# A change to a kernel

A Trainium2 kernel in raw Bass. Each change is traced through the code before it is run; then its result is given, and at the end why.

## The inputs

From the reference program:

~~~python
D_MODEL = 1024
BATCH = 1
SEQ = 128
DEPTH = 2
DEC_BATCH = 1
DEC_SEQ = 256
PAST_LEN = 128
GRID_W = 64
N_MIXERS = 2
N_LAYERS_A = (DEPTH + 1) // 2
N_LAYERS_B = DEPTH // 2
CONV_W = 5
CHUNK = 64
E_A = 2 * D_MODEL
H_A = 4
DH_A = E_A // H_A
QKV_BLOCK = 4
E_B = 2 * D_MODEL
P_B = 64
H_B = E_B // P_B
G_B = 4
HG_B = H_B // G_B
D_STATE = 128
MOE_GROUPS = 4
MOE_EXPERTS = 4
TOP_K_E = 2
D_FF_E = 256
ALPHA = (2.0 * DEPTH) ** 0.25
BETA = (8.0 * DEPTH) ** -0.25
EPS = 1e-5
kernel_name = 'hybrid_mlstm_ssd_hmoe_diffusion_step'
~~~

The reference program's inputs, by name, type and shape:

~~~text
x_prompt: float32 [1, 128, 1024]
x_sample: float32 [1, 256, 1024]
state_mlstm_C: float32 [1, 1, 2, 4, 512, 512]
state_mlstm_n: float32 [1, 1, 2, 4, 512]
state_mlstm_m: float32 [1, 1, 2, 4]
state_ssd: float32 [1, 1, 2, 32, 64, 128]
c: float32 [1, 1024]
c_ctx: float32 [1024]
ada_w: float32 [2, 1024, 6144]
ada_b: float32 [2, 6144]
ln_w: float32 [2, 2, 1024]
ln_b: float32 [2, 2, 1024]
a_w_in: float32 [1, 1024, 4096]
a_conv_w: float32 [1, 5, 2048]
a_conv_b: float32 [1, 2048]
a_w_q: float32 [1, 512, 4, 4]
a_w_k: float32 [1, 512, 4, 4]
a_w_v: float32 [1, 512, 4, 4]
a_w_gates: float32 [1, 6144, 16]
a_b_gates: float32 [1, 16]
a_norm_w: float32 [1, 2048]
a_skip: float32 [1, 2048]
a_w_down: float32 [1, 2048, 1024]
b_w_in: float32 [1, 1024, 5184]
b_conv_w: float32 [1, 5, 3072]
b_conv_b: float32 [1, 3072]
b_dt_bias: float32 [1, 2, 32]
b_a_log: float32 [1, 2, 32]
b_d_skip: float32 [1, 32]
b_norm_w: float32 [1, 2048]
b_w_out: float32 [1, 2048, 1024]
moe_w_rg: float32 [2, 1024, 4]
moe_b_rg: float32 [2, 4]
moe_w_re: float32 [2, 4, 1024, 4]
moe_b_re: float32 [2, 4, 4]
moe_w_gate: float32 [2, 4, 4, 1024, 256]
moe_w_up: float32 [2, 4, 4, 1024, 256]
moe_w_down: float32 [2, 4, 4, 256, 1024]
~~~

## The kernel

This version passes the check below. Parts that the changes do not touch are left out, as marked.

~~~python
from contextlib import ExitStack
import concourse.bass as bass
from concourse import mybir
F32 = mybir.dt.float32
ALU = mybir.AluOpType
ACT = mybir.ActivationFunctionType
X = mybir.AxisListType.X
P = 128
TP, TS = 128, 256
T = TP + TS
NT = T // P
STREAMS = ((0, TP), (TP, T))
D = 1024
KD = D // P
E2 = 2048
KE = E2 // P
DEPTH = 2
ALPHA = (2.0 * DEPTH) ** 0.25
EPS = 1e-5
TAPS = 5
PAD = TAPS // 2
W_PAD = T + 4 * PAD
H = 4
DH = E2 // H
KH = DH // P
G = 4
HG = 8
PH = 64
GRID = 64
ROWS = TS // GRID
NG = 4
NE = 4
FF = 256
NEXP = NG * NE
BIG = 1e30
CH = 64
MAXQ = (2 * T + NG * NE * (CH - 1)) // CH
MAXP = (MAXQ + 1) // 2
MINP = T // CH
RING = 3
ARENA = 37120
SLAB = 2048
def program(nc, i_, o_):
    ctx = ExitStack()
    with ctx:
        def sb(name, cols, parts=P):
            return ctx.enter_context(nc.sbuf_tensor(name, [parts, cols], F32))
        sems = {}
        def sem(name):
            if name not in sems:
                sems[name] = ctx.enter_context(nc.semaphore(name))
            return sems[name]
        banks = [ctx.enter_context(nc.psum_tensor(f"bank{b}", [P, 512], F32)) for b in range(8)]
        SMALL = 16 * 24
        def v3(ap, n):
            return ap.rearrange("p (n c) -> p n c", n=n)
        def v4(ap, a, b):
            return ap.rearrange("p (a b c) -> p a b c", a=a, b=b)
        xT = v3(sb("xT", KD * T)[:, :], KD)
# ... lines 60 to 64 left out
        ident = sb("ident", P)
# ... lines 66 to 78 left out
        d_skip = sb("d_skip", KE)
        rank = sb("rank", 4)
        before = sb("before", P)
        chunk_no = sb("chunk_no", 2 * MAXP, 1)
        slots = ctx.enter_context(nc.sbuf_tensor("slots", [P, 2 * NT], mybir.dt.uint32))
        plan = ctx.enter_context(nc.sbuf_tensor("plan", [1, 2 * MAXP + 1], mybir.dt.int32))
        xg = [nc.dram_tensor(f"xg{l}", [2 * MAXP * CH, D], F32, kind="Internal").ap() for l in range(DEPTH)]
        yg = [nc.dram_tensor(f"yg{l}", [2 * MAXP * CH, D], F32, kind="Internal").ap() for l in range(DEPTH)]
        sm = sb("sm", 308)
        nT = sm[:, 128:160].rearrange("p (d h j) -> p d h j", d=2, h=H)
        c_wi = sm[:, 160:176].rearrange("p (t d h) -> p t d h", t=2, d=2)
        c_nM = sm[:, 176:200].rearrange("p (t d h) -> p t d h", t=NT, d=2)
        c_fl = sm[:, 200:224].rearrange("p (t d h) -> p t d h", t=NT, d=2)
        c_wk = sm[:, 224:232]
# ... lines 93 to 100 left out
        at = [0]
        def region(cols, start=None):
            if start is not None:
                at[0] = start
            a = at[0]
            at[0] += cols
            assert at[0] <= ARENA, at[0]
            return arena[:, a:a + cols], a
# ... lines 109 to 131 left out
        zeros = a_cst[:, 1, 0:256]
# ... lines 133 to 169 left out
        m_w = v3(region(6 * SLAB)[0], 6)
        m_xc = v3(region(2 * D)[0][0:CH, :], 2)
        m_hg = region(2 * KD * CH)[0].rearrange("p (u c) -> p u c", u=2)
        m_sg = v3(region(2 * 2 * CH)[0], 2)
        m_a = region(4 * CH)[0].rearrange("p (u f c) -> p u f c", u=2, f=2)
        m_o = v3(region(2 * D)[0][0:CH, :], 2)
        m_y = region(2 * NT * D)[0].rearrange("p (i t c) -> p i t c", i=2, t=NT)
# ... lines 177 to 203 left out
        PROWS = (112, 128, 104, 120, 32)
        slabs = []
        ada_w, a_in, a_dn, b_in, b_dn = i_["ada_w"], i_["a_w_in"], i_["a_w_down"], i_["b_w_in"], i_["b_w_out"]
        def kslab(w, c0, k0=0, n=256):
            return w[k0 * P:(k0 + KD) * P, c0:c0 + n].rearrange("(k p) c -> p k c", p=P)
        ada_at = [0]
        def add_ada(n):
            for _ in range(n):
                l, s = divmod(ada_at[0], 24)
                slabs.append(("ada", kslab(ada_w[l], 256 * s)))
                ada_at[0] += 1
# ... lines 215 to 242 left out
        def slot(n):
            return ring[:, (n % RING) * SLAB:(n % RING + 1) * SLAB]
# ... lines 245 to 253 left out
        def read(stage):
            return sem(stage + "_read")
        def claim(pe, stage, bank=None, reads=1):
            k = stage_n.get(stage, 0)
            stage_n[stage] = k + 1
            if bank is None:
                bank = next_bank[0] % 6
                next_bank[0] += 1
            if occupant[bank]:
                pe.wait_ge(*occupant[bank])
            occupant[bank] = (read(stage), reads * (k + 1))
            return (stage, k, bank), banks[bank]
        def finish(ins, key=None):
            n_filled[0] += 1
            ins.then_inc(filled, 1)
            if key:
                group[key[:2]] = (key[2], n_filled[0])
        def await_bank(eng, stage, k):
            b, n = group[stage, k]
            eng.wait_ge(filled, n)
            return banks[b]
        block = ctx.enter_context(nc.Block())
        mm = nc.tensor.matmul
        @block.tensor
        def _(pe):
            n_slab = [0]
            def slab(kind):
                n = n_slab[0]
                assert slabs[n][0] == kind, (n, slabs[n][0], kind)
                n_slab[0] = n + 1
                pe.wait_ge(slab_in[n % RING], landed[n])
                return n, slot(n)
            def used(n):
                slab_free[n] = n_filled[0]
# ... lines 288 to 303 left out
            def project(stage, kind, ready):
                n, w = slab(kind)
                w = v3(w, KD)
                for j in (0, 1):
                    key, ps = claim(pe, stage)
                    for k in range(KD):
                        ready(k)
                        last = mm(ps[:, 0:T], w[:, k, P * j:P * j + P], hT[:, k, :], start=k == 0, stop=k == KD - 1)
                    finish(last, key)
                used(n)
            def project_back(stage, kind, src, ready):
                for s in range(4):
                    keys = [claim(pe, stage) for _ in range(2)]
# ... lines 317 to 329 left out
            def layer_norm(n):
                key, ps = claim(pe, "mean", reads=KD)
                for k in range(KD):
                    pe.wait_ge(sem("r_ready"), KD * n + k + 1)
                    last = mm(ps[:, 0:T], ones_d[:, :], xT[:, k, :], start=k == 0, stop=k == KD - 1)
                finish(last, key)
                key, ps = claim(pe, "var")
                for k in range(KD):
                    pe.wait_ge(sem("sq_ready"), KD * n + k + 1)
                    last = mm(ps[:, 0:T], ones_d[:, :], hT[:, k, :], start=k == 0, stop=k == KD - 1)
                finish(last, key)
            def moe(l):
                L = f"_{l}"
# ... lines 343 to 370 left out
                        pe.wait_ge(*occupant[b])
                        occupant[b] = None
                fill = sem("mfill" + L)
                def pair(p, first):
                    for u in (0, 1):
                        pe.wait_ge(sem(f"mx_in{u}" + L), p * 16 + 16)
                        if not first:
                            pe.wait_ge(sem("mT_read" + L), p * 2 + (u - 1))
                        mm(banks[u][:, 0:CH], m_xc[:, u, 0:P], ident[0:CH, 0:CH])
                        for k in range(1, KD):
                            last = nc.tensor.transpose(banks[u][:, CH * k:CH * k + CH], m_xc[:, u, P * k:P * k + P],
                                                       ident[0:CH, 0:CH])
                        last.then_inc(fill, 1)
                    for u in (0, 1):
                        pe.wait_ge(sem("mT_read" + L), p * 2 + (u + 1))
                        for s in (0, 1):
                            pe.wait_ge(sem(f"mw_in{3 * u + s}" + L), p * 16 + 16)
                            if u or not first:
                                pe.wait_ge(sem(("mgate_read", "mup_read")[s] + L), p * 2 + u)
                            for j in (0, 1):
                                for k in range(KD):
                                    last = mm(banks[2 + s][:, CH * j:CH * j + CH],
                                              v3(m_w[:, 3 * u + s, :], KD)[:, k, P * j:P * j + P],
                                              m_hg[:, u, CH * k:CH * k + CH], start=k == 0, stop=k == KD - 1)
                            last.then_inc(fill, 1)
                    for u in (0, 1):
                        pe.wait_ge(sem(f"mw_in{3 * u + 2}" + L), p * 16 + 16)
                        pe.wait_ge(sem("mup_read" + L), p * 2 + (u + 1))
                        for m in (0, 1):
                            if not first:
                                pe.wait_ge(sem("mdn_read" + L), p * 4 + (2 * u + m - 3))
                            for f in (0, 1):
                                last = mm(banks[4 + 2 * u + m][0:CH, :], m_a[:, u, f, :],
                                          v3(m_w[:, 3 * u + 2, :], 2)[:, f, 512 * m:512 * m + 512],
                                          start=f == 0, stop=f == 1)
                            last.then_inc(fill, 1)
                pe.wait_ge(sem("planned"), l + 1)
                pairs = pe.value_load(plan[0:1, 2 * MAXP:2 * MAXP + 1], min_val=MINP, max_val=MAXP)
                pair(0, True)
                with pe.Fori(1, pairs) as p:
                    pair(p, False)
                pe.wait_ge(sem("mT_read" + L), pairs * 2)
                pe.wait_ge(sem("mgate_read" + L), pairs * 2)
                pe.wait_ge(sem("mup_read" + L), pairs * 2)
                pe.wait_ge(sem("mdn_read" + L), pairs * 4)
                pe.wait_ge(sem("moe_sum"), NT * l + NT)
                for m in range(KD):
# ... lines 418 to 643 left out
                def broadcast(u):
                    d, hh = u % 2, u // 2
                    key, ps = claim(pe, "acsb", bank=u % 4)
                    row = 32 * d + HG * g + hh
                    finish(mm(ps[:, 0:T], ident[0:64, row:row + 1].to_broadcast([64, P]), b_acs,
                              start=True, stop=True), key)
# ... lines 650 to 697 left out
        def _(sp):
            sp.dma_start(x_tok[:, 0, :], i_["x_prompt"][0]).then_inc(sem("x_in"), 16)
            sp.dma_start(x_tok[:, 1:3, :], i_["x_sample"][0].rearrange("(t p) c -> p t c", p=P)).then_inc(sem("x_in"), 16)
            def moe(l):
                L = f"_{l}"
                wg = i_["moe_w_gate"][l].rearrange("g e k f -> (g e) k f")
                wu = i_["moe_w_up"][l].rearrange("g e k f -> (g e) k f")
                wd = i_["moe_w_down"][l].rearrange("g e f k -> (g e) f k")
                sp.wait_ge(sem("planned"), l + 1)
                pairs = sp.value_load(plan[0:1, 2 * MAXP:2 * MAXP + 1], min_val=MINP, max_val=MAXP)
                def pair(p, first):
                    for u in (0, 1):
                        q = p * 2 + u
                        if first:
                            e = sp.value_load(plan[0:1, q:q + 1], min_val=0, max_val=NEXP - 1)
                        else:
                            e = sp.value_load(plan[0:1, bass.ds(q, 1)], min_val=0, max_val=NEXP - 1)
                        if not first:
                            sp.wait_ge(sem("mfill" + L), p * 10 + (u - 9))
                        elif u == 0:
                            sp.wait_ge(sem("scattered"), 16 * 2 * NT * (l + 1))
                        x = xg[l][CH * q:CH * q + CH, :] if first else xg[l][bass.ds(q * CH, CH), :]
                        sp.dma_start(m_xc[:, u, :], x).then_inc(sem(f"mx_in{u}" + L), 16)
                        for s, w in enumerate((wg, wu, wd)):
                            if not first:
                                sp.wait_ge(sem("mfill" + L), p * 10 + ((3, 4, 8) if u == 0 else (5, 6, 10))[s] - 10)
                            src = w[bass.ds(e, 1)].rearrange("o (k p) f -> p (o k) f", p=P)
                            sp.dma_start(v3(m_w[:, 3 * u + s, :], KD if s < 2 else 2), src).then_inc(
                                sem(f"mw_in{3 * u + s}" + L), 16)
                pair(0, True)
                with sp.Fori(1, pairs) as p:
                    pair(p, False)
            for n, (kind, src) in enumerate(slabs):
                for l in range(DEPTH):
                    if n == min(moe_at[l] + RING, len(slabs)):
                        moe(l)
                if n >= RING:
                    sp.wait_ge(filled, slab_free[n - RING])
                k, c = src.shape[1], src.shape[2]
                sp.dma_start(v3(slot(n)[:, 0:k * c], k), src).then_inc(slab_in[n % RING], 16)
            moe(1)
        @block.gpsimd
        def _(pool):
            pl = nc.gpsimd
            n_link = [0]
            def link(ins):
                n_link[0] += 1
                ins.then_inc(sem("pool_step"), 1)
                pool.wait_ge(sem("pool_step"), n_link[0])
            pl.memset(ones[:, :], 1.0)
            pl.memset(ones_d[:, :], 1.0 / D)
# ... lines 749 to 794 left out
            for dst, src in small:
                pool.dma_start(dst, src, allow_slow_non_contiguous=True).then_inc(sem("small_in"), 16)
            pool.wait_ge(sem("small_in"), SMALL)
            for c in range(KE):
                if c >= 2:
                    pool.wait_ge(filled, group["vT", c - 2][1])
                for q in range(3):
                    ins = pl.tensor_tensor(out=a_bd[:, c % 2, q], in0=a_wq[:, q, c, :].unsqueeze(1).to_broadcast([P, 32, 4]),
                                           in1=bm, op=ALU.mult)
                ins.then_inc(sem("bd_ready"), 1)
            def moe(l):
                L = f"_{l}"
                pool.wait_ge(sem("slots_ready"), l + 1)
                pool.wait_ge(sem("cleared"), 32 * DEPTH)
                for t in range(NT):
                    pool.wait_ge(read("ht"), 2 * NT * l + 2 * t + 2)
                    for i in range(2):
                        pool.indirect_dma_start(
                            out=xg[l][:, :], out_offset=bass.IndirectOffsetOnAxis(slots[:, NT * i + t:NT * i + t + 1], 0),
                            in_=m_h[:, t, :], in_offset=None).then_inc(sem("scattered"), 16)
                pool.wait_ge(sem("results_out"), l + 1)
                for t in range(NT):
                    for i in range(2):
                        pool.indirect_dma_start(
                            out=m_y[:, i, t, :], out_offset=None, in_=yg[l][:, :],
                            in_offset=bass.IndirectOffsetOnAxis(slots[:, NT * i + t:NT * i + t + 1], 0),
                        ).then_inc(sem(f"gathered{t}"), 16)
            pool.wait_ge(sem("h_ready"), 8)
            for l in range(DEPTH):
                for rows in (xg[l], yg[l][2 * MINP * CH:, :]):
                    pool.dma_start(rows.rearrange("(p a) (b c) -> p (a b) c", p=P, c=256),
                                   zeros[:, :].unsqueeze(1).to_broadcast([P, rows.shape[0] // P * 4, 256])
                                   ).then_inc(sem("cleared"), 16)
            moe(0)
            pool.wait_ge(sem("h_ready"), 17)
            pl.memset(b_pre.rearrange("p k t -> p (k t)"), 0.0).then_inc(sem("pads"), 1)
            pool.wait_ge(read("bcol1"), 1)
            for g in range(G):
                pool.wait_ge(read("xt"), 4 * g + 4)
                for d in range(2):
                    if g:
                        pool.wait_ge(filled, group["sn", 2 * (g - 1) + d][1])
                    pl.tensor_tensor(out=b_wx[:, d, :].rearrange("p (h c) -> p h c", h=HG),
                                     in0=b_x[:, 0, 512 * g:512 * g + 512].rearrange("p (h c) -> p h c", h=HG),
                                     in1=b_col[:, 512 + 32 * d + HG * g:512 + 32 * d + HG * g + HG]
                                     .unsqueeze(2).to_broadcast([P, HG, PH]), op=ALU.mult).then_inc(sem("wx_ready"), 1)
            moe(1)
        @block.scalar
        def _(act):
            ac = nc.scalar.activation
            n_link = [0]
            def link(ins):
                n_link[0] += 1
                ins.then_inc(sem("act_step"), 1)
                act.wait_ge(sem("act_step"), n_link[0])
# ... lines 850 to 864 left out
            for tile, r0, n, src in prows:
                act.dma_start(prow[r0:r0 + n, tile, :], src).then_inc(sem("prow_in"), 16)
            act.wait_ge(read("par"), 1)
            ac(csil[:, :], par[:, 0, 96:112], ACT.Silu).then_inc(sem("csil_ready"), 1)
            for k in range(KD):
                ps = await_bank(act, "xT", k)
                ac(xT[:, k, :], ps[:, 0:T], ACT.Copy).then_inc(read("xT"), 1)
            def modulate(l, shift, permuted, k):
                for v, (t0, t1) in enumerate(STREAMS):
                    out, src = hT[:, k, t0:t1], xT[:, k, t0:t1]
                    if permuted and v:
                        out = out.rearrange("p (w r) -> p r w", r=ROWS)
                        src = src.rearrange("p (r w) -> p r w", r=ROWS)
                    last = ac(out, src, ACT.Identity, bias=mod[:, l, shift + k, v:v + 1],
                              scale=mod[:, l, shift + 8 + k, v:v + 1])
                last.then_inc(sem("h_ready"), 1)
# ... lines 881 to 885 left out
            def conv_silu(c, cbuf, bias, out, ready):
                act.wait_ge(sem("conv_ready"), c + 1)
                ac(out[:, 0:TP], cbuf[:, 0:TP], ACT.Silu, bias=bias)
                ac(out[:, TP:T], cbuf[:, TP + 2 * PAD:], ACT.Silu, bias=bias).then_inc(sem(ready), 1)
            def padded(dst, ps, stage):
                ac(dst[:, PAD:PAD + TP], ps[:, 0:TP], ACT.Copy)
                ac(dst[:, TP + 3 * PAD:T + 3 * PAD], ps[:, TP:T], ACT.Copy).then_inc(read(stage), 1)
            for c in range(KE):
                padded(a_xu[:, c, :], await_bank(act, "xu", c), "xu")
# ... lines 895 to 897 left out
            for c in range(KE):
                ps = await_bank(act, "qT", c)
                ac(a_qT[:, c, :], ps[:, 0:T], ACT.Copy).then_inc(read("qT"), 1)
                ps = await_bank(act, "vT", c)
                if c >= 2:
                    act.wait_ge(filled, group["v", c - 2][1])
                ac(a_vb[:, c % 2, :], ps[:, 0:T], ACT.Copy).then_inc(read("vT"), 1)
            act.wait_ge(sem("gate_x"), 1)
            link(ac(a_u, a_u, ACT.Exp))
            ac(a_u, a_u, ACT.Ln, bias=1.0).then_inc(sem("gate_ln"), 1)
            for c in range(KE):
                ac(a_xc[:, c, :], a_xc[:, c, :], ACT.Copy, scale=a_sk(c)).then_inc(sem("skip_ready"), 1)
            act.wait_ge(sem("gate_m"), 1)
            for d in range(2):
# ... lines 912 to 916 left out
            def weights_exp(h):
                for d in range(2):
                    act.wait_ge(read("abc"), 2 * h + d + 1)
                    ac(a_E[:, h % 2, d, :], a_E[:, h % 2, d, :], ACT.Exp).then_inc(sem("e_ready"), 1)
            weights_exp(0)
            for h in range(H):
# ... lines 923 to 927 left out
                for t in range(2):
                    ps = await_bank(act, "qc0", 2 * h + t)
                    ac(a_tmp[:, t, :], ps[:, :], ACT.Copy, scale=cw(h, t, 0)).then_inc(read("qc0"), 1)
                if h:
                    act.wait_ge(filled, group["pv", NT * h - 1][1])
                ps = await_bank(act, "pTS", h)
                ac(a_pT[:, 0:4 * P], ps[:, :], ACT.Copy).then_inc(read("pTS"), 1)
                ps = await_bank(act, "pTP", h)
                ac(a_pT[:, 4 * P:5 * P], ps[:, 0:P], ACT.Copy).then_inc(read("pTP"), 1)
                for d in range(2):
                    for j in range(KH):
                        n = (2 * h + d) * KH + j
                        ps = await_bank(act, "cn", n)
                        if n == 1:
                            act.wait_ge(sem("cleared"), 32 * DEPTH)
                        if n >= 2:
                            act.wait_ge(sem(f"out_c{n % 2}"), 16 * (n // 2))
                        ac(a_cst[:, n % 2, :], ps[:, :], ACT.Copy).then_inc(read("cn"), 1)
                        act.wait_ge(read("cn"), n + 1)
                        act.dma_start(o_["C"][0, 0, d, h, P * j:P * j + P, :], a_cst[:, n % 2, :]).then_inc(sem(f"out_c{n % 2}"), 16)
            act.wait_ge(sem("hvar_ready"), 1)
# ... lines 949 to 951 left out
            for c in range(KE):
                ps = await_bank(act, "z", c)
                ac(a_sz[:, c, :], ps[:, 0:T], ACT.Silu).then_inc(read("z"), 1)
            def layer_norm(n, l, i, after):
                for k in range(KD):
# ... lines 957 to 968 left out
            def moe(l):
                L = f"_{l}"
                act.wait_ge(sem("route_a"), 2 * l + 1)
                ac(r_eg, r_eg, ACT.Exp).then_inc(sem("route_b"), 1)
                act.wait_ge(sem("route_a"), 2 * l + 2)
                ac(r_e2, r_e2, ACT.Exp).then_inc(sem("route_b"), 1)
                for n in range(2 * NT):
                    ps = await_bank(act, "ht", 2 * NT * l + n)
                    ac(m_h[:, n // 2, 512 * (n % 2):512 * (n % 2) + 512], ps[:, :], ACT.Copy).then_inc(read("ht"), 1)
                fill = sem("mfill" + L)
                def pair(p, first):
                    for u in (0, 1):
                        act.wait_ge(fill, p * 10 + (u + 1))
                        if not first:
                            act.wait_ge(fill, p * 10 + (2 * u - 6))
                        ac(m_hg[:, u, :], banks[u][:, :], ACT.Copy).then_inc(sem("mT_read" + L), 1)
                    for u in (0, 1):
                        act.wait_ge(fill, p * 10 + (3 + 2 * u))
                        if not first:
                            act.wait_ge(sem("mup_read" + L), p * 2 + (u - 1))
                        ac(m_sg[:, u, :], banks[2][:, 0:2 * CH], ACT.Silu).then_inc(sem("mgate_read" + L), 1)
                    for u in (0, 1):
                        if not first:
                            act.wait_ge(sem(f"mout{u}" + L), p * 16)
                        for m in (0, 1):
                            act.wait_ge(fill, p * 10 + (7 + 2 * u + m))
                            ac(m_o[:, u, 512 * m:512 * m + 512], banks[4 + 2 * u + m][0:CH, :],
                               ACT.Copy).then_inc(sem("mdn_read" + L), 1)
                        act.wait_ge(sem("mdn_read" + L), p * 4 + (2 * u + 2))
                        q = p * 2 + u
                        out = yg[l][CH * q:CH * q + CH, :] if first else yg[l][bass.ds(q * CH, CH), :]
                        act.dma_start(out, m_o[:, u, :]).then_inc(sem(f"mout{u}" + L), 16)
                act.wait_ge(sem("cleared"), 32 * DEPTH)
                act.wait_ge(sem("planned"), l + 1)
                pairs = act.value_load(plan[0:1, 2 * MAXP:2 * MAXP + 1], min_val=MINP, max_val=MAXP)
                pair(0, True)
                with act.Fori(1, pairs) as p:
                    pair(p, False)
                for u in range(2):
                    act.wait_ge(sem(f"mout{u}" + L), pairs * 16)
                ac(m_mark, ident[:, 0:1], ACT.Copy).then_inc(sem("results_out"), 1)
            act.wait_ge(sem("mod_ready"), 2)
            layer_norm(0, 0, 0, (0, 24, False))
# ... lines 1012 to 1019 left out
            def b_silu(c):
                out, w = (b_bc[:, c, :], 16 + c) if c < 8 else (b_xs[:, c - 8, :], c - 8)
                act.wait_ge(sem("bconv_ready"), c + 1)
                cb = b_cbuf[:, c % 2, :]
                ac(out[:, 0:TP], cb[:, 0:TP], ACT.Silu, bias=b_cbias(w))
                ac(out[:, TP:T], cb[:, TP + 2 * PAD:], ACT.Silu, bias=b_cbias(w)).then_inc(sem("xs_ready"), 1)
            for c in range(24):
                ps = await_bank(act, "xbc", c)
# ... lines 1028 to 1036 left out
            for c in range(8):
                ps = await_bank(act, "h0", c)
                ac(b_h0[:, c // 4, 512 * (c % 4):512 * (c % 4) + 512], ps[:, :], ACT.Copy).then_inc(read("h0"), 1)
            ps = await_bank(act, "Bt", 0)
            ac(b_Bt.rearrange("p g n -> p (g n)"), ps[:, :], ACT.Copy).then_inc(read("Bt"), 1)
            for c in range(KE):
                ps = await_bank(act, "xt", c)
                ac(b_x[:, :, P * c:P * c + P], v3(ps[:, 0:T], NT), ACT.Copy).then_inc(read("xt"), 1)
            for g in range(G):
                for d in range(2):
                    n = 2 * g + d
                    ps = await_bank(act, "sn", n)
                    if n >= 2:
                        act.wait_ge(sem(f"out_s{n % 2}"), 16 * (n // 2))
                    ac(b_st[:, n % 2, :], ps[:, :], ACT.Copy).then_inc(read("sn"), 1)
                    act.wait_ge(read("sn"), n + 1)
                    act.dma_start(o_["s"][0, 0, d, HG * g:HG * g + HG].rearrange("(k j) p n -> (j p) k n", j=2),
                                  v3(b_st[:, n % 2, :], 4)).then_inc(sem(f"out_s{n % 2}"), 16)
            for g in range(G):
                if g >= 2:
                    act.wait_ge(sem("w_ready"), 2 * HG * (g - 1))
                ps = await_bank(act, "cbP", g)
                ac(b_cb[:, g % 2, 0:P], ps[:, 0:P], ACT.Copy).then_inc(read("cbP"), 1)
                ps = await_bank(act, "cbS", g)
                ac(b_cb[:, g % 2, P:5 * P], ps[:, :], ACT.Copy).then_inc(read("cbS"), 1)
                for u in range(2 * HG):
                    act.wait_ge(read("acsb"), 2 * HG * g + u + 1)
                    e = b_E[:, (u // 2) % 2, u % 2, :]
                    ac(e, e, ACT.Exp).then_inc(sem("be_ready"), 1)
            for c in range(KE):
                ps = await_bank(act, "zb", c)
                ac(b_z[:, c, :], ps[:, 0:T], ACT.Silu).then_inc(read("zb"), 1)
            for c in range(KE):
                act.wait_ge(sem("g_ready"), c + 1)
                ac(b_sq[:, c, :], b_xs[:, c, :], ACT.Square).then_inc(sem("gsq_ready"), 1)
                ac(b_xs[:, c, :], b_xs[:, c, :], ACT.Copy, scale=b_nw(c)).then_inc(sem("gB_ready"), 1)
            act.wait_ge(read("msq"), 1)
            ac(l_rs, l_v, ACT.Sqrt).then_inc(sem("rms_sqrt"), 1)
# ... lines 1075 to 1094 left out
        def _(dve):
            ve = nc.vector
            n_link = [0]
            def step(ins):
                n_link[0] += 1
                ins.then_inc(sem("dve_step"), 1)
            def settle():
                dve.wait_ge(sem("dve_step"), n_link[0])
            def link(ins):
                step(ins)
                settle()
# ... lines 1106 to 1108 left out
            def ada(part, l, j0, j1):
                ps = await_bank(dve, "ada", part)
                bias = par[:, 0, 48 * l + j0:48 * l + j1].unsqueeze(2).to_broadcast([P, j1 - j0, 2])
                ve.tensor_tensor(out=mod[:, l, j0:j1, :], in0=ps[:, 2 * j0:2 * j1].rearrange("p (j v) -> p j v", v=2),
                                 in1=bias, op=ALU.add).then_inc(read("ada"), 1)
                dve.wait_ge(read("ada"), part + 1)
                for s in (8, 32):
                    if j0 <= s < j1:
                        last = ve.tensor_scalar(mod[:, l, s:s + 8, :], mod[:, l, s:s + 8, :], 1.0, None, ALU.add)
                last.then_inc(sem("mod_ready"), 1)
            dve.wait_ge(read("par"), 5)
            ada(0, 0, 0, 16)
            def conv(c, src, dst, w, ready):
                last = ve.tensor_scalar(dst, src[:, 0:W_PAD - 2 * PAD], w(0), None, ALU.mult)
                for j in range(1, TAPS):
                    link(last)
                    last = ve.scalar_tensor_tensor(out=dst, in0=src[:, j:j + W_PAD - 2 * PAD], scalar=w(j), in1=dst,
                                                   op0=ALU.mult, op1=ALU.add)
                last.then_inc(sem(ready), 1)
# ... lines 1128 to 1150 left out
            def both_ways(f):
                for d in range(2):
                    for v, (t0, t1) in enumerate(STREAMS):
                        view = (lambda ap, t0=t0, t1=t1: ap[:, t0:t1]) if d == 0 else \
                            (lambda ap, t0=t0, t1=t1: ap[:, t0:t1][:, ::-1])
                        step(f(d, v, view, t1 - t0))
                settle()
# ... lines 1158 to 1178 left out
            TILES = ((0, 0, P), (1, P, TS), (2, P + TS, TS))
            def strip(d, t):
                s = (strip_f, strip_b)[d]
                return s[:, P:2 * P] if t == 0 else s[:, P:3 * P] if t == 1 else s[:, 0:2 * P]
            def weights(h):
                E = a_E[:, h % 2]
# ... lines 1185 to 1310 left out
            def bc(ap, n):
                return ap.unsqueeze(len(ap.shape)).to_broadcast(list(ap.shape) + [n])
            rk = rank[:, :].unsqueeze(1).to_broadcast([P, NT, 4])
            def first_max(src, mx, out, tmp):
                link(ve.tensor_reduce(mx, src, X, ALU.max))
                link(ve.tensor_tensor(out=tmp, in0=src, in1=bc(mx, 4), op=ALU.is_equal))
                link(ve.tensor_tensor(out=tmp, in0=tmp, in1=rk, op=ALU.mult))
                link(ve.tensor_reduce(r_mp, tmp, X, ALU.max))
                link(ve.tensor_tensor(out=out, in0=tmp, in1=bc(r_mp, 4), op=ALU.is_equal))
            def moe(l):
                L = f"_{l}"
# ... lines 1322 to 1362 left out
                link(ins)
                ve.tensor_copy(slots[:, :], m_sf.rearrange("p i t -> p (i t)")).then_inc(sem("slots_ready"), 1)
                link(ve.tensor_tensor(out=m_cmp, in0=m_end[0:1, :].unsqueeze(1).to_broadcast([1, 2 * MAXP, NEXP]),
                                      in1=bc(chunk_no[:, :], NEXP), op=ALU.is_le))
# ... lines 1367 to 1372 left out
                link(ve.tensor_reduce(m_eq[:, 0:1], m_cmp[:, 0, 0:MAXP], X, ALU.add))
                ve.tensor_copy(plan[0:1, 2 * MAXP:2 * MAXP + 1], m_eq[:, 0:1]).then_inc(sem("planned"), 1)
                dve.wait_ge(sem("route_b"), 2 * l + 2)
                link(ve.tensor_reduce(r_gs, r_eg, X, ALU.add))
                link(ve.scalar_tensor_tensor(out=r_w1, in0=r_e2, scalar=1.0, in1=r_gs, op0=ALU.add, op1=ALU.mult))
                link(ve.reciprocal(r_w1, r_w1))
                link(ve.tensor_tensor(out=r_w2, in0=r_w1, in1=r_e2, op=ALU.mult))
                def pair(p, first):
                    for u in (0, 1):
                        dve.wait_ge(sem("mgate_read" + L), p * 2 + (u + 1))
                        dve.wait_ge(sem("mfill" + L), p * 10 + (4 + 2 * u))
                        if not first:
                            dve.wait_ge(sem("mfill" + L), p * 10 + (2 * u - 2))
                        ve.tensor_tensor(out=m_a[:, u].rearrange("p f c -> p (f c)"), in0=m_sg[:, u, :],
                                         in1=banks[3][:, 0:2 * CH], op=ALU.mult).then_inc(sem("mup_read" + L), 1)
                pairs = dve.value_load(plan[0:1, 2 * MAXP:2 * MAXP + 1], min_val=MINP, max_val=MAXP)
                pair(0, True)
                with dve.Fori(1, pairs) as p:
                    pair(p, False)
                for t in range(NT):
                    dve.wait_ge(sem(f"gathered{t}"), 32 * (l + 1))
                    link(ve.tensor_scalar(m_y[:, 0, t, :], m_y[:, 0, t, :], r_w1[:, t:t + 1], None, ALU.mult))
                    ve.scalar_tensor_tensor(out=m_y[:, 0, t, :], in0=m_y[:, 1, t, :], scalar=r_w2[:, t:t + 1],
                                            in1=m_y[:, 0, t, :], op0=ALU.mult, op1=ALU.add).then_inc(sem("moe_sum"), 1)
                for m in range(KD):
                    if m >= 2:
# ... lines 1399 to 1437 left out
            def rows_done():
                dve.wait_ge(sem("wr_exp"), 1)
                dve.wait_ge(sem("es_exp"), 1)
                ve.tensor_tensor(out=b_es[:, 0:TP], in0=b_u[:, 0:TP], in1=b_dt[:, 0:TP],
                                 op=ALU.mult).then_inc(sem("brows_ready"), 1)
# ... lines 1443 to 1463 left out
                def segments(d):
                    cb = b_cb[:, g % 2, :]
                    if d == 0:
                        return ((0, 0, P, 0, strip_b[:, P:2 * P], cb[:, 0:P]),
                                (1, P, 2 * P, TP, strip_b[:, P:3 * P], cb[:, P:3 * P]),
                                (2, 3 * P, P, 2 * P, strip_b[:, P:2 * P], cb[:, 4 * P:5 * P]))
                    return ((0, 0, P, 0, strip_f[:, P:2 * P], cb[:, 0:P]),
                            (1, P, P, TP, strip_f[:, P:2 * P], cb[:, P:2 * P]),
                            (2, 2 * P, 2 * P, TP, strip_f[:, 0:2 * P], cb[:, 3 * P:5 * P]))
                def args(hh):
                    n = HG * g + hh
                    if n >= 2:
                        dve.wait_ge(filled, group["w_used", n - 2])
                    for d in range(2):
                        r = 32 * d + n
                        ps = await_bank(dve, "acsb", 2 * n + d)
                        for i, (t, o, w, s0, mask, _) in enumerate(segments(d)):
                            ins = ve.scalar_tensor_tensor(out=b_E[:, hh % 2, d, o:o + w], in0=ps[:, s0:s0 + w],
                                                          scalar=nacs(t, r), in1=mask, op0=ALU.add, op1=ALU.min)
                        ins.then_inc(read("acsb"), 1)
# ... lines 1484 to 1540 left out
_INS = ["x_prompt", "x_sample", "state_mlstm_C", "state_mlstm_n", "state_mlstm_m", "state_ssd", "c", "c_ctx",
# ... lines 1542 to 1545 left out
_OUTS = {"yp": (1, TP, D), "ys": (1, TS, D), "C": (1, 1, 2, H, DH, DH), "n": (1, 1, 2, H, DH), "m": (1, 1, 2, H),
         "s": (1, 1, 2, G * HG, PH, P)}
def kernel(**inputs):
# ... lines 1549 to 1553 left out
    for name in _INS:
        a = np.ascontiguousarray(inputs[name])
        arrays["in_" + name] = a
        ins[name] = nc.dram_tensor("in_" + name, a.shape, mybir.dt.from_np(a.dtype), kind="ExternalInput").ap()
    for name, shape in _OUTS.items():
        outs[name] = nc.dram_tensor("out_" + name, shape, F32, kind="ExternalOutput").ap()
# ... lines 1560 to 1563 left out
~~~

## The check

Each version is built for the chip and then run in the instruction-level simulator with its race detector on. The run must end, and the outputs must be finite and agree with the reference within bounds. A version can fail by a data race, a semaphore race, a deadlock, NaN or inf, wrong values, a read of memory that it has not written, or a refusal by the build. The simulator fills memory that was never written with NaN and refuses most reads of bytes that still belong to an earlier tile.

## Change 1, to the kernel above

~~~diff
--- before.py
+++ after.py
@@ -33,7 +33,7 @@
 FF = 256
 NEXP = NG * NE
 BIG = 1e30
-CH = 64
+CH = 128
 MAXQ = (2 * T + NG * NE * (CH - 1)) // CH
 MAXP = (MAXQ + 1) // 2
 MINP = T // CH
@@ -82,8 +82,8 @@
         chunk_no = sb("chunk_no", 2 * MAXP, 1)
         slots = ctx.enter_context(nc.sbuf_tensor("slots", [P, 2 * NT], mybir.dt.uint32))
         plan = ctx.enter_context(nc.sbuf_tensor("plan", [1, 2 * MAXP + 1], mybir.dt.int32))
-        xg = [nc.dram_tensor(f"xg{l}", [2 * MAXP * CH, D], F32, kind="Internal").ap() for l in range(DEPTH)]
-        yg = [nc.dram_tensor(f"yg{l}", [2 * MAXP * CH, D], F32, kind="Internal").ap() for l in range(DEPTH)]
+        xg = nc.dram_tensor("xg", [2 * MAXP * CH, D], F32, kind="Internal").ap()
+        yg = nc.dram_tensor("yg", [2 * MAXP * CH, D], F32, kind="Internal").ap()
         sm = sb("sm", 308)
         nT = sm[:, 128:160].rearrange("p (d h j) -> p d h j", d=2, h=H)
         c_wi = sm[:, 160:176].rearrange("p (t d h) -> p t d h", t=2, d=2)
@@ -374,22 +374,21 @@
                 def pair(p, first):
                     for u in (0, 1):
                         pe.wait_ge(sem(f"mx_in{u}" + L), p * 16 + 16)
-                        if not first:
-                            pe.wait_ge(sem("mT_read" + L), p * 2 + (u - 1))
-                        mm(banks[u][:, 0:CH], m_xc[:, u, 0:P], ident[0:CH, 0:CH])
+                        if u and not first:
+                            pe.wait_ge(sem("mdn_read" + L), p * 4)
+                        mm(banks[2 * u][:, 0:CH], m_xc[:, u, 0:P], ident[0:CH, 0:CH])
                         for k in range(1, KD):
-                            last = nc.tensor.transpose(banks[u][:, CH * k:CH * k + CH], m_xc[:, u, P * k:P * k + P],
-                                                       ident[0:CH, 0:CH])
+                            last = nc.tensor.transpose(banks[2 * u + k // 4][:, CH * (k % 4):CH * (k % 4) + CH],
+                                                       m_xc[:, u, P * k:P * k + P], ident[0:CH, 0:CH])
                         last.then_inc(fill, 1)
                     for u in (0, 1):
                         pe.wait_ge(sem("mT_read" + L), p * 2 + (u + 1))
                         for s in (0, 1):
                             pe.wait_ge(sem(f"mw_in{3 * u + s}" + L), p * 16 + 16)
-                            if u or not first:
-                                pe.wait_ge(sem(("mgate_read", "mup_read")[s] + L), p * 2 + u)
                             for j in (0, 1):
+                                o = CH * (2 * s + j)
                                 for k in range(KD):
-                                    last = mm(banks[2 + s][:, CH * j:CH * j + CH],
+                                    last = mm(banks[4 + u][:, o:o + CH],
                                               v3(m_w[:, 3 * u + s, :], KD)[:, k, P * j:P * j + P],
                                               m_hg[:, u, CH * k:CH * k + CH], start=k == 0, stop=k == KD - 1)
                             last.then_inc(fill, 1)
@@ -397,10 +396,8 @@
                         pe.wait_ge(sem(f"mw_in{3 * u + 2}" + L), p * 16 + 16)
                         pe.wait_ge(sem("mup_read" + L), p * 2 + (u + 1))
                         for m in (0, 1):
-                            if not first:
-                                pe.wait_ge(sem("mdn_read" + L), p * 4 + (2 * u + m - 3))
                             for f in (0, 1):
-                                last = mm(banks[4 + 2 * u + m][0:CH, :], m_a[:, u, f, :],
+                                last = mm(banks[(6, 2)[u] + m][0:CH, :], m_a[:, u, f, :],
                                           v3(m_w[:, 3 * u + 2, :], 2)[:, f, 512 * m:512 * m + 512],
                                           start=f == 0, stop=f == 1)
                             last.then_inc(fill, 1)
@@ -706,24 +703,23 @@
                 sp.wait_ge(sem("planned"), l + 1)
                 pairs = sp.value_load(plan[0:1, 2 * MAXP:2 * MAXP + 1], min_val=MINP, max_val=MAXP)
                 def pair(p, first):
+                    experts = []
                     for u in (0, 1):
                         q = p * 2 + u
-                        if first:
-                            e = sp.value_load(plan[0:1, q:q + 1], min_val=0, max_val=NEXP - 1)
-                        else:
-                            e = sp.value_load(plan[0:1, bass.ds(q, 1)], min_val=0, max_val=NEXP - 1)
+                        at = plan[0:1, q:q + 1] if first else plan[0:1, bass.ds(q, 1)]
+                        experts.append(sp.value_load(at, min_val=0, max_val=NEXP - 1))
                         if not first:
                             sp.wait_ge(sem("mfill" + L), p * 10 + (u - 9))
                         elif u == 0:
                             sp.wait_ge(sem("scattered"), 16 * 2 * NT * (l + 1))
-                        x = xg[l][CH * q:CH * q + CH, :] if first else xg[l][bass.ds(q * CH, CH), :]
+                        x = xg[CH * q:CH * q + CH, :] if first else xg[bass.ds(q * CH, CH), :]
                         sp.dma_start(m_xc[:, u, :], x).then_inc(sem(f"mx_in{u}" + L), 16)
-                        for s, w in enumerate((wg, wu, wd)):
-                            if not first:
-                                sp.wait_ge(sem("mfill" + L), p * 10 + ((3, 4, 8) if u == 0 else (5, 6, 10))[s] - 10)
-                            src = w[bass.ds(e, 1)].rearrange("o (k p) f -> p (o k) f", p=P)
-                            sp.dma_start(v3(m_w[:, 3 * u + s, :], KD if s < 2 else 2), src).then_inc(
-                                sem(f"mw_in{3 * u + s}" + L), 16)
+                    for u, s, w, n in ((0, 0, wg, 3), (0, 1, wu, 4), (1, 0, wg, 5), (1, 1, wu, 6), (0, 2, wd, 8), (1, 2, wd, 10)):
+                        if not first:
+                            sp.wait_ge(sem("mfill" + L), p * 10 + (n - 10))
+                        src = w[bass.ds(experts[u], 1)].rearrange("o (k p) f -> p (o k) f", p=P)
+                        sp.dma_start(v3(m_w[:, 3 * u + s, :], KD if s < 2 else 2), src).then_inc(
+                            sem(f"mw_in{3 * u + s}" + L), 16)
                 pair(0, True)
                 with sp.Fori(1, pairs) as p:
                     pair(p, False)
@@ -805,26 +801,25 @@
             def moe(l):
                 L = f"_{l}"
                 pool.wait_ge(sem("slots_ready"), l + 1)
-                pool.wait_ge(sem("cleared"), 32 * DEPTH)
+                pool.wait_ge(sem("cleared"), 32)
                 for t in range(NT):
                     pool.wait_ge(read("ht"), 2 * NT * l + 2 * t + 2)
                     for i in range(2):
                         pool.indirect_dma_start(
-                            out=xg[l][:, :], out_offset=bass.IndirectOffsetOnAxis(slots[:, NT * i + t:NT * i + t + 1], 0),
+                            out=xg[:, :], out_offset=bass.IndirectOffsetOnAxis(slots[:, NT * i + t:NT * i + t + 1], 0),
                             in_=m_h[:, t, :], in_offset=None).then_inc(sem("scattered"), 16)
                 pool.wait_ge(sem("results_out"), l + 1)
                 for t in range(NT):
                     for i in range(2):
                         pool.indirect_dma_start(
-                            out=m_y[:, i, t, :], out_offset=None, in_=yg[l][:, :],
+                            out=m_y[:, i, t, :], out_offset=None, in_=yg[:, :],
                             in_offset=bass.IndirectOffsetOnAxis(slots[:, NT * i + t:NT * i + t + 1], 0),
                         ).then_inc(sem(f"gathered{t}"), 16)
             pool.wait_ge(sem("h_ready"), 8)
-            for l in range(DEPTH):
-                for rows in (xg[l], yg[l][2 * MINP * CH:, :]):
-                    pool.dma_start(rows.rearrange("(p a) (b c) -> p (a b) c", p=P, c=256),
-                                   zeros[:, :].unsqueeze(1).to_broadcast([P, rows.shape[0] // P * 4, 256])
-                                   ).then_inc(sem("cleared"), 16)
+            for rows in (xg, yg[2 * MINP * CH:, :]):
+                pool.dma_start(rows.rearrange("(p a) (b c) -> p (a b) c", p=P, c=256),
+                               zeros[:, :].unsqueeze(1).to_broadcast([P, rows.shape[0] // P * 4, 256])
+                               ).then_inc(sem("cleared"), 16)
             moe(0)
             pool.wait_ge(sem("h_ready"), 17)
             pl.memset(b_pre.rearrange("p k t -> p (k t)"), 0.0).then_inc(sem("pads"), 1)
@@ -939,7 +934,7 @@
                         n = (2 * h + d) * KH + j
                         ps = await_bank(act, "cn", n)
                         if n == 1:
-                            act.wait_ge(sem("cleared"), 32 * DEPTH)
+                            act.wait_ge(sem("cleared"), 32)
                         if n >= 2:
                             act.wait_ge(sem(f"out_c{n % 2}"), 16 * (n // 2))
                         ac(a_cst[:, n % 2, :], ps[:, :], ACT.Copy).then_inc(read("cn"), 1)
@@ -979,26 +974,23 @@
                 def pair(p, first):
                     for u in (0, 1):
                         act.wait_ge(fill, p * 10 + (u + 1))
-                        if not first:
-                            act.wait_ge(fill, p * 10 + (2 * u - 6))
-                        ac(m_hg[:, u, :], banks[u][:, :], ACT.Copy).then_inc(sem("mT_read" + L), 1)
+                        ac(m_hg[:, u, 0:512], banks[2 * u][:, :], ACT.Copy)
+                        ac(m_hg[:, u, 512:1024], banks[2 * u + 1][:, :], ACT.Copy).then_inc(sem("mT_read" + L), 1)
                     for u in (0, 1):
                         act.wait_ge(fill, p * 10 + (3 + 2 * u))
-                        if not first:
-                            act.wait_ge(sem("mup_read" + L), p * 2 + (u - 1))
-                        ac(m_sg[:, u, :], banks[2][:, 0:2 * CH], ACT.Silu).then_inc(sem("mgate_read" + L), 1)
+                        ac(m_sg[:, u, :], banks[4 + u][:, 0:2 * CH], ACT.Silu).then_inc(sem("mgate_read" + L), 1)
                     for u in (0, 1):
                         if not first:
                             act.wait_ge(sem(f"mout{u}" + L), p * 16)
                         for m in (0, 1):
                             act.wait_ge(fill, p * 10 + (7 + 2 * u + m))
-                            ac(m_o[:, u, 512 * m:512 * m + 512], banks[4 + 2 * u + m][0:CH, :],
+                            ac(m_o[:, u, 512 * m:512 * m + 512], banks[(6, 2)[u] + m][0:CH, :],
                                ACT.Copy).then_inc(sem("mdn_read" + L), 1)
                         act.wait_ge(sem("mdn_read" + L), p * 4 + (2 * u + 2))
                         q = p * 2 + u
-                        out = yg[l][CH * q:CH * q + CH, :] if first else yg[l][bass.ds(q * CH, CH), :]
+                        out = yg[CH * q:CH * q + CH, :] if first else yg[bass.ds(q * CH, CH), :]
                         act.dma_start(out, m_o[:, u, :]).then_inc(sem(f"mout{u}" + L), 16)
-                act.wait_ge(sem("cleared"), 32 * DEPTH)
+                act.wait_ge(sem("cleared"), 32)
                 act.wait_ge(sem("planned"), l + 1)
                 pairs = act.value_load(plan[0:1, 2 * MAXP:2 * MAXP + 1], min_val=MINP, max_val=MAXP)
                 pair(0, True)
@@ -1381,10 +1373,8 @@
                     for u in (0, 1):
                         dve.wait_ge(sem("mgate_read" + L), p * 2 + (u + 1))
                         dve.wait_ge(sem("mfill" + L), p * 10 + (4 + 2 * u))
-                        if not first:
-                            dve.wait_ge(sem("mfill" + L), p * 10 + (2 * u - 2))
                         ve.tensor_tensor(out=m_a[:, u].rearrange("p f c -> p (f c)"), in0=m_sg[:, u, :],
-                                         in1=banks[3][:, 0:2 * CH], op=ALU.mult).then_inc(sem("mup_read" + L), 1)
+                                         in1=banks[4 + u][:, 2 * CH:4 * CH], op=ALU.mult).then_inc(sem("mup_read" + L), 1)
                 pairs = dve.value_load(plan[0:1, 2 * MAXP:2 * MAXP + 1], min_val=MINP, max_val=MAXP)
                 pair(0, True)
                 with dve.Fori(1, pairs) as p:
~~~

### Trace

1. The diff, hunk by hunk.
 - Constants: CH 64→128, so MAXQ, MAXP, MINP and every CH-shaped view move.
 - `xg`, `yg`: one DRAM tensor each instead of one per layer.
 - PE transposes: banks 0,1 for u=0 and 2,3 for u=1. The `mT_read` wait goes, an `mdn_read` wait comes for u=1.
 - PE gate and up: bank `4 + u`, columns `CH * (2 * s + j)`. The `mgate_read`/`mup_read` wait goes.
 - PE down: banks 6,7 for u=0 and 2,3 for u=1. The `mdn_read` wait goes.
 - SP: two live expert registers, weight loads reordered.
 - Pool: two clears instead of four, threshold 32, single xg/yg.
 - ACT: threshold 32, two copies per transpose, silu from bank `4 + u`, output from 6,7 or 2,3, two waits gone.
 - DVE: up from bank `4 + u` columns 256:512, one wait gone.

2. Sizes. MAXQ = (768 + 16·127)//128 = 21, MAXP = 11, MINP = 3. xg has 22·128 = 2816 rows, 22 per partition of the clear view. yg from row 768 has 2048 rows, 16 per partition. Both divide. 768 routed rows need at least 6 chunks, so 3 pairs, which agrees with MINP. Rows 0 to 767 of yg are written by pairs 0 to 2 and the rest by the clear.

3. Arena. `m_hg` grows by 1024 columns, `m_sg` by 256, `m_a` by 256. The start and the following regions are left out, so the sum against ARENA cannot be formed. The rounding that makes `m_end` is also left out (moe is partly hidden), so whether it follows CH is not decided here.

4. Could the layers collide in the single xg? Layer 0's reads of xg finish before `mx_in`, which PE waits on. PE feeds ACT, ACT increments `results_out`, and Pool waits `results_out` ≥ 1 before its layer 0 gathers. Layer 1's scatters come later on Pool, behind `slots_ready` ≥ 2. No open access there.

5. And in yg? DVE waits `gathered{t}` ≥ 32 for each t, then increments `moe_sum`, and PE waits `moe_sum` ≥ 3 before its later work. Layer 1's yg writes depend on `fill` of layer 1, hence on that PE position. Padding rows of xg keep layer 0 tokens, which are finite. Row contents do not mix in the transposes, and gate, up and down keep each token in its own column or row, so padding cannot reach gathered rows.

6. `cleared`: two DMAs of 16 give 32, and all three waits ask for 32. Full count, both landed.

7. Transposes with CH = 128. Bank `2u + k//4`, column `128·(k%4)`: four blocks of 512 B fill one 2 KiB bank. Bank `2u+1` now begins with a transpose and no `mm`. Does a transpose there add to old data? The call carries no start flag, and the flag the builder sets is not printed. This stays unknown and carries no verdict.

8. Fill order per pair: 1, 2 transposes; 3 gate0; 4 up0; 5 gate1; 6 up1; 7, 8 down0; 9, 10 down1. Reuse of banks at p = 1:
 - Banks 0,1: PE waited `mT_read` ≥ 2 in pair 0, so ACT has read them.
 - Banks 2,3 for T1: `pe.wait_ge(sem("mdn_read" + L), p * 4)` asks 4, and the last two of these are down1's reads.
 - Banks 4,5 for gate: PE waited `mup_read` ≥ 2 before down1 of pair 0, and DVE waits `mgate_read` before that.
 - Banks 6,7: the same `mdn_read` ≥ 4 wait at T1.
 - Banks 2,3 for down1 within a pair: `mT_read` ≥ p·2+2 was waited before gate1.
 A middle trip p = 2 asks 8 and the last trip 4(pairs−1), with the same meaning.

9. Removed SBUF waits. ACT's `m_hg` write at p = 1 waits fill ≥ 11 or 12, above the 4 and 6 its readers signal. The Trainium skill's TensorE page says MATMULs complete in program order, so this covers them. `m_sg` at p = 1 waits fill ≥ 13; PE reaches 13 only after `mup_read` ≥ 2. `m_a` waits fill ≥ 14, above 8 and 10. The dropped waits were redundant.

10. SP order. At p = 1 the waits are 1, 2, 3, 4, 5, 6, 8, 10, rising. No PE step for fill 1 to 10 needs a pair 1 load, so no cycle. Each m_w slot is reloaded after its last reader: gate0 3, up0 4, down0 8.

11. Is a bank shared inside one u? For u = 0, s = 0, j = 0,1: `o = CH * (2 * s + j)` gives 0 and 128 in bank 4, then fill becomes 3. For s = 1, `o` is 256 and 384, again bank 4. Between them PE waits only `mw_in1` ≥ 16. The old wait on `mgate_read` is gone, and formerly up had bank 3 to itself.
 ACT on the other side: `act.wait_ge(fill, p * 10 + (3 + 2 * u))`, that is fill ≥ 3, then silu reads `banks[4 + u][:, 0:2 * CH]`, bank 4 columns 0:256. That read starts as gate0 ends, which is just when PE may start the 16 up matmuls into bank 4.
 PE's next waits (`mw_in3`, `mw_in4`) name no ACT event, and the first `mup_read` wait stands after all gate and up work. ACT does not wait for fill 4. Nothing orders the silu read against the up writes, for either u or any p.

12. Do disjoint columns save it? The bytes differ, 0:1024 against 1024:2048 of the bank. The Trainium skill's PSUM page says an engine read and a TensorE write in one bank × quadrant collide also at disjoint columns: error raised, reader mostly wrong. All 128 partitions are used by both, so all quadrants meet. In pair 0 the later landing of `wu` could happen to separate them; that is timing. In a later pair, with the loads prefetched, up follows gate at once.

13. The DVE read of up waits `mgate_read` and fill 4 or 6, so it meets neither ACT nor PE in its bank; PE is then in bank 5 or beyond. Gate1 in bank 5 beside DVE in bank 4 is separate.

14. Weighing. Layer sharing, removed waits and loads hold up. The unordered PE write of up against ACT's read of gate in banks 4 and 5 remains, present on every trip. The hidden rounding, the arena sum and the transpose flag are undecided. The forecast is a PSUM bank conflict, with residual doubt whether the detector counts conflict by bank or by byte.

Verdict before the run: it fails with a data race (chance of passing: 27 in 100).

### Result

The version failed with a data race.

~~~text
PsumBankConflict: PSUM bank conflict (core 0): Activation READ(bank4) and the earlier PE WRITE(bank4) both use PSUM bank 4, partitions 0-31, and nothing orders them: the earlier instruction is PE instruction #1908 and engine Activation is only synchronized with PE instructions through #1898.
Prior Instruction I-2592 :  PE Matmult out=[dt.float32@bank4_set+384:[[512, 128], [1, 128]]] in=[dt.float32@arena_set+17536:[[37120, 128], [1, 128]], dt.float32@arena_set+5504:[[37120, 128], [1, 128]]] start_tensor_calc=False stop_tensor_calc=False tile_size=(128, 128) tile_position=(0, 0) 
Current Instruction I-6064 : ACT Activation wait:S[mfill_0]>=3 out=[dt.float32@arena_set+19456:[[37120, 128], [1, 256]]] in=[dt.float32@bank4_set:[[512, 128], [1, 256]], 0, 1, 0] func=ActivationFunctionType.Silu  update:S[mgate_read_0]++1
~~~

## Trying a fix

Step 11 found this fault. PE #1908 writes column 384 of bank 4, which is `o` for u = 0, s = 1, j = 1. The Activation silu waits only for `mfill_0` ≥ 3 and is ordered through #1898. It must wait until up is finished, for either u.

~~~diff
--- before.py
+++ after.py
@@ -978,5 +978,5 @@
                         ac(m_hg[:, u, 512:1024], banks[2 * u + 1][:, :], ACT.Copy).then_inc(sem("mT_read" + L), 1)
                     for u in (0, 1):
-                        act.wait_ge(fill, p * 10 + (3 + 2 * u))
+                        act.wait_ge(fill, p * 10 + (4 + 2 * u))
                         ac(m_sg[:, u, :], banks[4 + u][:, 0:2 * CH], ACT.Silu).then_inc(sem("mgate_read" + L), 1)
                     for u in (0, 1):
~~~

Silu now waits fill 4 or 6, the signal of the last up write into its bank. PE next writes that bank after `mup_read`, which DVE raises after `mgate_read`. No cycle arises: up needs no silu of its own pair, and down comes later. Banks `2 * u + 1` now start with a transpose whose flag is not printed, and hidden planning code may not follow CH, so wrong values remain possible. Chance of passing: 73 in 100.

The patched version passed the check.

The run confirms that the later silu wait closes the reported conflict and that no second fault stops the simulator; the patched version was not run on a chip. The patch cures the fault for both `u`. It gives up any overlap of a silu with the up matmuls of its own `u`. "It must wait until up is finished" is too strong: a PE wait on `mgate_read` before up would also order the pair.

## Why change 1 failed

The Trainium skill's PSUM page gives the rule: a TensorE write and a ScalarE read in one bank and quadrant collide even at disjoint columns, with an error raised and mostly wrong reads. Before the change gate had bank 2 and up had bank 3, so a silu could run beside the up matmuls of its own `u` without a wait. A chip would be harmed whenever the two overlap.

The trace in hindsight. Steps 11 and 12 decided it, with the right pair, bank and columns. Step 11 has one slip that leaves its conclusion standing. Its "PE's next waits (`mw_in3`, `mw_in4`)" omits the wait on `mT_read` ≥ p·2+2 before gate1, which is an ACT event, but one that ACT raises before the silu. The old wait on `mgate_read`, which step 11 names as gone, stood before gate; the one between gate and up was on `mup_read`. Both concerned the previous `u`, so neither ordered up against the silu of its own `u`. The first result settles the doubt in step 14: the checker counts by bank and partitions, not by bytes. The patched version, with only the silu's wait changed, shows that the arena, the hidden rounding and the transpose flag pass the check; these rested on left-out lines or unseen builder behaviour.

To carry over. When two matmul groups are packed into one PSUM bank, check that the reader of either group is ordered against every matmul write into the same bank and 32-partition quadrants, not merely against those to its own columns.
